# A change to a kernel

A Trainium2 kernel in Tile for eight cores. Each change is traced through the code before it is run; then its result is given, and at the end why.

## The inputs

From the reference program:

~~~python
D_MODEL = 2048
BATCH = 1
SEQ = 256
DEPTH = 1
GRID_W = 64
CTX_LEN = 256
EPS = 1e-6
M_HEADS = 8
M_HEAD_DIM = 128
M_WIDTH = M_HEADS * M_HEAD_DIM
M_CHUNK = 128
CONV_K = 5
F_BIAS_LO = 3.0
F_BIAS_HI = 6.0
A_HEADS = 8
A_HALF_DIM = 64
A_V_DIM = 2 * A_HALF_DIM
A_WIDTH = A_HEADS * A_V_DIM
Q_BLOCK = 128
ROPE_BASE = 10000.0
P_HEADS = 8
N_KEYS = 128
N_EXPERTS = N_KEYS * N_KEYS
P_KEY_DIM = 256
P_TOPK = 16
TOKEN_BLOCK = 128
IN_SIZES = (M_WIDTH, M_WIDTH, M_WIDTH, M_WIDTH, 4 * M_HEADS, A_WIDTH, A_WIDTH, A_WIDTH, D_MODEL, D_MODEL)
P_IN = sum(IN_SIZES)
GATE_OFFSET = 4 * M_WIDTH
kernel_name = 'hybrid_mlstm_diffattn_peer_dit_layer'
_drawn_inputs = setup_float32
def setup_float32(seed: int = 0) -> dict:
    key = jax.random.key(0)
    ks = jax.random.split(key, 24)
    f32 = jnp.float32
    D = D_MODEL
    def nrm(k, shape, scale):
        return jax.random.normal(k, shape, f32) * scale
    f_bias = np.zeros((P_IN,), np.float32)
    f_lin = np.linspace(F_BIAS_LO, F_BIAS_HI, M_HEADS, dtype=np.float32)
    f_bias[GATE_OFFSET + M_HEADS:GATE_OFFSET + 2 * M_HEADS] = f_lin
    f_bias[GATE_OFFSET + 3 * M_HEADS:GATE_OFFSET + 4 * M_HEADS] = f_lin
    return {
        'x': nrm(ks[0], (BATCH, SEQ, D), 1.0),
        'c': nrm(ks[1], (BATCH, D), 1.0),
        'ctx': nrm(ks[2], (BATCH, CTX_LEN, D), 1.0),
        'c_ctx': nrm(ks[3], (D,), 1.0),
        'w_mod': nrm(ks[4], (DEPTH, D, 6 * D), 0.5 * D ** -0.5),
        'b_mod': nrm(ks[5], (DEPTH, 6 * D), 0.02),
        'norm1_w': 1.0 + nrm(ks[6], (DEPTH, D), 0.02),
        'w_in': nrm(ks[7], (DEPTH, D, P_IN), D ** -0.5),
        'b_in': nrm(ks[8], (DEPTH, P_IN), 0.02) + jnp.asarray(f_bias),
        'conv_w': nrm(ks[9], (DEPTH, CONV_K, 2 * M_WIDTH), CONV_K ** -0.5),
        'conv_b': nrm(ks[10], (DEPTH, 2 * M_WIDTH), 0.02),
        'm_norm_w': 1.0 + nrm(ks[11], (DEPTH, M_HEADS, M_HEAD_DIM), 0.02),
        'lambdas': nrm(ks[12], (DEPTH, 4, A_HALF_DIM), 0.1),
        'a_norm_w': 1.0 + nrm(ks[13], (DEPTH, A_V_DIM), 0.02),
        'w_pa': nrm(ks[14], (DEPTH, M_WIDTH, D), M_WIDTH ** -0.5),
        'w_pb': nrm(ks[15], (DEPTH, A_WIDTH, D), A_WIDTH ** -0.5),
        'w_out': nrm(ks[16], (DEPTH, D, D), D ** -0.5),
        'norm2_w': 1.0 + nrm(ks[17], (DEPTH, D), 0.02),
        'w_pq': nrm(ks[18], (DEPTH, D, P_HEADS * P_KEY_DIM), D ** -0.5),
        'sub_keys': nrm(ks[19], (DEPTH, P_HEADS, 2, N_KEYS, P_KEY_DIM // 2), (P_KEY_DIM // 2) ** -0.5),
        'expert_u': nrm(ks[20], (DEPTH, N_EXPERTS, D), D ** -0.5),
        'expert_v': nrm(ks[21], (DEPTH, N_EXPERTS, D), (P_HEADS * P_TOPK) ** -0.5),
        'final_norm_w': 1.0 + nrm(ks[22], (D,), 0.02),
    }
def setup_float32(seed=0):
    import zlib
    import numpy as np
    out = dict(_drawn_inputs(seed))
    spreads = {}
    factors = {'b_mod': 3.341,
     'norm1_w': 8.0,
     'conv_b': 30.315,
     'm_norm_w': 8.0,
     'lambdas': 7.283,
     'a_norm_w': 8.0,
     'norm2_w': 8.0,
     'w_pq': 3.797,
     'sub_keys': 3.756,
     'expert_u': 4.238,
     'expert_v': 3.782,
     'final_norm_w': 7.997}
    for name, (base, spread) in spreads.items():
        noise = np.random.default_rng([zlib.crc32(name.encode()), seed]).standard_normal(out[name].shape)
        drawn = base * np.exp(spread * noise) if base else spread * noise
        out[name] = jnp.asarray(drawn.astype(out[name].dtype))
    for name, factor in factors.items():
        out[name] = (out[name] * factor).astype(out[name].dtype)
    return out
def setup_inputs():
    return {k: jnp.asarray(v).astype(jnp.bfloat16) for k, v in setup_float32(0).items()}
~~~

## The kernel

This version passes the check below. Parts that the changes do not touch are left out, as marked.

~~~python
import numpy as np
import ml_dtypes
import concourse.bass as bass
from concourse import mybir
from concourse.kernels.custom_comms.mesh import tile_mesh_allgather_device, tile_mesh_alltoall_device
F = mybir.dt.float32
B = mybir.dt.bfloat16
H = mybir.dt.float16
U32 = mybir.dt.uint32
A = mybir.ActivationFunctionType
OP = mybir.AluOpType
AX = mybir.AxisListType
G8 = [list(range(8))]
# ... lines 14 to 16 left out
def input_shard_spec():
# ... lines 18 to 22 left out
        "sub_keys": (None, ALL, None, None, None),
        "m_norm_w": (None, ALL, None),
        "expert_u": (None, ALL, None),
        "expert_v": (None, ALL, None),
# ... lines 27 to 33 stand in the diff
            c[m * 64 + 32 + j, 128 + m * 64 + j] = -1.0
            c[m * 64 + j, 128 + m * 64 + 32 + j] = 1.0
    c[:, 256:384] = p[:, None] <= p[None, :]
    c[:, 384:512] = p[:, None] >= p[None, :]
# ... lines 38 to 40 left out
    c[:, 896:898] = 1.0
    c[:, 900:902] = 1.0
    for g in range(4):
        for i in range(4):
# ... lines 45 to 55 stand in the diff
    inv = (10000.0 ** (-np.arange(0, 32, 2, dtype=np.float32) / np.float32(32))).astype(np.float32)
# ... lines 57 to 69 stand in the diff
    V, S, P, T, Q = nc.vector, nc.scalar, nc.gpsimd, nc.tensor, nc.sync
    pid = nc.partition_id()
    dbg = dbg or (lambda name, ap: None)
    ins = {k: v[(slice(None),) * len(v.shape)] for k, v in ins.items()}
    x, ctx, w_in, w_mod = ins["x"], ins["ctx"], ins["w_in"], ins["w_mod"]
    cst_b = nc.inline_tensor(_const_bf16(), name="cst_b")
    cst_f = nc.inline_tensor(_const_f32(), name="cst_f")
    KB = 1024
    R1 = 0
    R2 = 80 * KB
    R3 = 146 * KB
    ptr = {"1": R1, "2": R2, "3": R3}
    lim = {"1": R2, "2": R3, "3": 207 * KB}
    import contextlib
    with contextlib.ExitStack() as st:
        pool = st.enter_context(tc.sbuf_pool(name="sb", bufs=1))
        pp = st.enter_context(tc.psum_pool(name="pp", bufs=8))
        first = contextlib.ExitStack()
        first.enter_context(tc.manual_schedule(engines={mybir.EngineType.PE, mybir.EngineType.DVE, mybir.EngineType.Activation}))
        offs = {}
        def at(name, shape, dt, reg, over=None):
            n = int(np.prod(shape[1:])) * {F: 4, B: 2, H: 2, U32: 4}[dt]
            if over is not None:
                o, m = offs[over]
                assert n <= m, (name, over)
                return pool.tile(shape, dt, name=name, tag=name, offset=o)
            o = ptr[reg]
            ptr[reg] = o + (n + 31) // 32 * 32
            offs[name] = (o, n)
            assert ptr[reg] <= lim[reg], (name, reg, ptr[reg], lim[reg])
            return pool.tile(shape, dt, name=name, tag=name, offset=o)
        def ps():
            return pp.tile([128, 512], F, name="ps", tag="ps")
        def bc(ap, shape):
            return ap.broadcast_to(shape)
        def mm(out, l, r, start, stop, **k):
            T.matmul(out, l, r, start=start, stop=stop, **k)
        STG = ptr["3"]
        ptr["3"] += 24 * KB
# ... lines 109 to 115 left out
        def stage(name, shape, dt):
            i = stg_i[0] % 3
            stg_i[0] += 1
            return pool.tile(shape, dt, name=name, tag=name, offset=STG + i * 8 * KB)
        epsT = at("epsT", [128, 1], F, "3")
        V.memset(epsT[:], EPS)
        zeroT = at("zeroT", [128, 1], F, "3")
        V.memset(zeroT[:], 0.0)
        lnT = at("lnT", [128, 1], F, "3")
# ... lines 125 to 131 stand in the diff
            mm(wps[:], warm[:, 0:128], warm[:], True, True)
        S.preload_act_table_set("natural_log_exp_and_others")
        cc = at("cc", [128, 2, 16], B, "2")
        S.dma_start(out=cc[:, 0, :], in_=ins["c"][0].rearrange("(p k) -> p k", p=128))
# ... lines 136 to 143 stand in the diff
        Q.dma_start(out=n1row[:], in_=ins["norm1_w"][:, bass.ds(pid * 256, 256)])
        def load_mod(j, off=None):
            if off is None:
                t = stage(f"wm{j}", [128, 16, 256], B)
            else:
                t = pool.tile([128, 16, 256], B, name=f"wm{j}", tag=f"wm{j}", offset=off)
            Q.dma_start(out=t[:], in_=w_mod[0].rearrange("(p k) f -> p k f", p=128)[:, :, bass.ds(pid * 256 + 2048 * j, 256)])
            return t
        wm0 = load_mod(0)
        wm1 = load_mod(1, R1 + 62 * KB)
        cs = stage("cs", [128, 2, 2048], B)
        Q.dma_start(out=cs[:], in_=ctx[0].rearrange("(a p) f -> p a f", p=128))
        prow = at("prow", [14, 128], B, "2")
        P.dma_start(out=prow[0:5, :], in_=ins["conv_w"][0, :, bass.ds(pid * 128, 128)])
        P.dma_start(out=prow[5:6, :], in_=ins["conv_b"][:, bass.ds(pid * 128, 128)])
        P.dma_start(out=prow[6:11, :], in_=ins["conv_w"][0, :, bass.ds(pid * 128 + 1024, 128)])
        P.dma_start(out=prow[11:12, :], in_=ins["conv_b"][:, bass.ds(pid * 128 + 1024, 128)])
        P.dma_start(out=prow[12:13, :], in_=ins["m_norm_w"][0])
        P.dma_start(out=prow[13:14, :], in_=ins["a_norm_w"])
        lamt = pool.tile([128, 4, 64], B, name="lamt", tag="lamt", offset=R1 + 79 * KB)
        P.dma_start(out=lamt[:].rearrange("p a b -> p (a b)"), in_=ins["lambdas"].rearrange("o a b -> o (a b)").broadcast_to([128, 256]))
        b_in = ins["b_in"]
        brow = at("brow", [1, 1440], B, "2")
        P.dma_start(out=brow[:, 512:896].rearrange("o (a f) -> o a f", a=3), in_=b_in[:, 4128:7200].rearrange("o (a f) -> o a f", a=3)[:, :, bass.ds(pid * 128, 128)])
        P.dma_start(out=brow[:, 0:512].rearrange("o (a f) -> o a f", a=4), in_=b_in[:, 0:4096].rearrange("o (a f) -> o a f", a=4)[:, :, bass.ds(pid * 128, 128)])
        P.dma_start(out=brow[:, 896:1408].rearrange("o (a f) -> o a f", a=2), in_=b_in[:, 7200:11296].rearrange("o (a f) -> o a f", a=2)[:, :, bass.ds(pid * 256, 256)])
        P.dma_start(out=brow[:, 1408:1440], in_=b_in[:, 4096:4128])
        ident = cb[:, 0:128]
        iota = cb[:, 768:896]
# ... lines 173 to 175 left out
        S.activation(ce[:], cF[:], A.Exp, scale=-1.0)
        V.tensor_scalar(ce[:], ce[:], 1.0, None, OP.add)
        V.reciprocal(ce[:], ce[:])
        V.tensor_tensor(cF[:], cF[:], ce[:], OP.mult)
        scT = at("scT", [128, 16, 4], H, "2")
# ... lines 181 to 184 left out
        V.tensor_tensor(lo, cFv, hi, OP.subtract)
        identF = at("identF", [128, 128], F, "3")
        P.tensor_copy(identF[:], ident)
        rotF = at("rotF", [128, 128], F, "2")
        P.tensor_copy(rotF[:], cb[:, 128:256])
        identH = at("identH", [128, 128], H, "3")
        P.tensor_copy(identH[:], ident)
        TFt = at("TF", [128, 640], B, "2")
        TF = TFt[:, :]
        selF = at("selF", [128, 12], F, "2")
        P.tensor_copy(selF[:], cb[:, 904:916])
        blkF = at("blkF", [128, 128], F, "3")
        P.tensor_copy(blkF[:], cb[:, 640:768])
        mskF = at("mskF", [128, 2, 128], F, "2")
        P.tensor_scalar(mskF[:].rearrange("p a b -> p (a b)"), cb[:, 256:512], -BIG, BIG, OP.mult, OP.add)
        def rstd(out, sumsq, n, bias=None):
            S.activation(out, sumsq, A.Ln, scale=1.0 / n, bias=epsT[:])
            S.activation(out, out, A.Exp, scale=-0.5, bias=(bias or zeroT)[:])
        xT = at("xT", [128, 16, 512], F, "2")
# ... lines 204 to 214 stand in the diff
            for a in range(2):
                i = 2 * b + a
                V.tensor_scalar(dh[:, i, :], ident, rs[:, b, a:a + 1], None, OP.mult)
                V.scalar_tensor_tensor(dl[:, i, :], ident, rs[:, b, a:a + 1], dh[:, i, :], OP.mult, OP.subtract)
        def flip_part(b, src, kk, copy):
            pt = ps()
            for e in range(2):
                for a in range(2):
                    o = pt[:, 256 * e + 128 * a:256 * e + 128 * a + 128]
                    l = src[:, a, 256 * kk + 128 * e:256 * kk + 128 * e + 128]
                    mm(o, l, dh[:, 2 * b + a, :], True, False)
                    mm(o, l, dl[:, 2 * b + a, :], False, True)
            copy(xT[:, 2 * kk:2 * kk + 2, 256 * b:256 * b + 256], pt[:].rearrange("p (e t) -> p e t", e=2))
        flip_stats(0, xs)
        for kk in range(8):
            flip_part(0, xs, kk, S.copy if kk % 2 else V.tensor_copy)
        def gemv(ptile, wts, js, width):
            n = len(wts)
            parts = 256 // width
            groups = [(a, h) for a in range(n) for h in range(parts)]
            V.memset(ptile[:, 0:width], 0.0)
            for k in range(16):
                for g, (a, h) in enumerate(groups):
                    mm(ptile[32 * g:32 * g + 4, 0:width], scT[:, k, :], wts[a][:, k, width * h:width * h + width], k == 0, False, tile_position=(0, 32 * g))
            for g, (a, h) in enumerate(groups):
                mm(ptile[32 * g:32 * g + 4, 0:width], cb[0:1, 900:904], bmrow[0:1, js[a], width * h:width * h + width], False, True, tile_position=(0, 32 * g))
        pm = ps()
        gemv(pm, (wm0, wm1), (0, 1), 128)
        rows1 = pool.tile([128, 128], F, name="rows1", tag="rows1", offset=R1 + 72 * KB)
        V.tensor_copy(rows1[:], pm[:, 0:128])
        pmt = ps()
# ... lines 246 to 251 stand in the diff
        V.tensor_copy(m1[:, :, :, 1], pmS[:, 0:4].rearrange("p (c b) -> p c b", b=2))
        for ct in range(2):
            m1_ready = V.tensor_scalar(m1[:, ct, :, 0], pmS[:, 4 + 2 * ct:6 + 2 * ct], 1.0, pmS[:, 8 + ct:9 + ct], OP.add, OP.mult)
        M1 = at("M1", [128, 8, 8], F, "2")
        tile_mesh_allgather_device(tc, M1[:], m1[:].rearrange("p a b c -> p (a b c)"), "R p f -> S p R f", replica_groups=G8)
# ... lines 257 to 263 stand in the diff
            return Q.dma_start(out=t[:], in_=w_in[0].rearrange("(k p) f -> p k f", p=128)[:, :, bass.ds(pid * n + base, n)])
# ... lines 265 to 271 stand in the diff
        Q.dma_start(out=wva[:, :, 0:128], in_=w_in[0].rearrange("(k p) f -> p k f", p=128)[:, :, bass.ds(pid * 128 + 6176, 128)])
        P.tensor_copy(wva[:, :, 128:132], wg[:].rearrange("p k (j h) -> p k j h", h=8)[:, :, :, bass.ds(pid, 1)].rearrange("p k j o -> p k (j o)"))
        load_w("km", 1024, 128)
        load_w("qm", 0, 128)
        load_w("vm", 2048, 128)
        bvrow = at("bvrow", [1, 260], B, "2")
        P.tensor_copy(bvrow[:, 0:128], brow[:, 768:896])
        P.tensor_copy(bvrow[:, 128:132], brow[:, 1408:1440].rearrange("p (j h) -> p j h", h=8)[:, :, bass.ds(pid, 1)].rearrange("p j o -> p (j o)"))
        P.tensor_copy(bvrow[:, 132:260], brow[:, 256:384])
# ... lines 281 to 292 stand in the diff
                P.tensor_scalar(o, xT[:, kt, 256 * b:256 * b + 256], M1v[:, kt, b, 0:1], None, OP.mult)
# ... lines 294 to 330 stand in the diff
                for t_, (nm, ct, b, _) in zip(tl, lst):
                    w_ = wcol[nm][:, k, 128 * ct:128 * ct + 128]
                    mm(t_[:, 0:258], w_, hT[:, k, 258 * b:258 * b + 258], k == 0, False)
                    if prec:
                        mm(t_[:, 0:256], w_, hl[:, k, 256 * b:256 * b + 256], False, False)
            for t_, (_, _, _, bo) in zip(tl, lst):
                mm(t_[:, 256:258], brow[0:1, bo:bo + 128], cb[0:1, 897:899], False, True)
            return tl
        def evac(out, p_):
            V.tensor_scalar(out, p_[:, 0:256], p_[:, 256:257], p_[:, 257:258], OP.add, OP.add)
        kaT = at("kaT", [128, 512], F, "6")
        qaT = at("qaT", [128, 256], F, "6")
        raw = at("raw", [128, 2, 256], F, "6")
        def rope(dst, src):
            pr = ps()
            mm(pr[:, 0:256], rotF[:], src, True, True)
            V.tensor_tensor(dst, src, cf[:, 0:256], OP.mult)
            V.tensor_tensor(src, pr[:, 0:256], cf[:, 256:512], OP.mult)
            V.tensor_tensor(dst, dst, src, OP.add)
        def rope_rot(src):
            pr = ps()
            mm(pr[:, 0:256], rotF[:], src, True, True)
            return pr
        def rope_fin(dst, src, pr):
# ... lines 355 to 376 stand in the diff
                off = 258 * (tt // 2) + 128 * (tt % 2)
                for k in range(16):
                    mm(pt[:, 0:n], hT[:, k, off:off + 128], w_[:, k, :], k == 0, False)
                mm(pt[:, 0:n], cf[0:4, 512 + 128 * (tt // 2):640 + 128 * (tt // 2)], srow[:], False, True)
                yield tt, pt
        va = at("va", [128, 4, 128], H, "6")
        Pm = [at(f"Pm{i}", [128, 2, 512], F, "6") for i in range(2)]
        At = [at(f"At{i}", [128, 512], H, "6") for i in range(2)]
        AtT = [at(f"AtT{i}", [128, 4, 128], H, "6") for i in range(2)]
# ... lines 386 to 388 left out
        ydT = at("ydT", [128, 256], H, "6")
        ossq = at("ossq", [128, 4], F, "6")
        YD = at("YD", [128, 8, 256], H, "6")
        def att_scores(tt):
            z = zz[tt]
            for m in range(2):
                sp = ps()
                mm(sp[:], qaT[64 * m:64 * m + 64, 128 * tt:128 * tt + 128], kaT[64 * m:64 * m + 64, :], True, True)
                mx = z[:, m:m + 1]
                V.reduce_max(mx, sp[:], AX.X)
                V.tensor_scalar(mx, mx, -0.125, None, OP.mult)
                S.activation(Pm[tt][:, m, :], sp[:], A.Exp, bias=mx, scale=0.125, accum_out=z[:, 2 + m:3 + m])
            V.reciprocal(z[:, 4:6], z[:, 2:4])
            V.tensor_tensor(z[:, 5:6], z[:, 5:6], nlam[:], OP.mult)
            V.tensor_scalar(Pm[tt][:, 1, :], Pm[tt][:, 1, :], z[:, 5:6], None, OP.mult)
            V.scalar_tensor_tensor(At[tt][:], Pm[tt][:, 0, :], z[:, 4:5], Pm[tt][:, 1, :], OP.mult, OP.add)
        def att_flip(tt):
            tp = ps()
            tpH = tp[:].bitcast(H)
            for s in range(4):
                T.transpose(tpH[:, 128 * s:128 * s + 128], At[tt][:, 128 * s:128 * s + 128], identH[:])
            S.copy(AtT[tt][:].rearrange("p a b -> p (a b)"), tpH[:, 0:512])
        def att_pv(tt):
            op_ = ps()
            for s in range(4):
                mm(op_[:, 0:128], AtT[tt][:, s, :], va[:, s, :], s == 0, s == 3)
            V.tensor_copy(oU[:, tt, :], op_[:, 0:128])
            S.activation(At[tt][:, 0:128], op_[:, 0:128], A.Square, accum_out=ossq[:, tt:tt + 1])
# ... lines 417 to 420 left out
        def att_send():
            tp = ps()
            for tt in range(2):
                T.transpose(tp[:, 128 * tt:128 * tt + 128], oN[:, tt, :], identF[:])
            V.tensor_scalar(ydT[:], tp[:, 0:256], pcol[:, 13:14], None, OP.mult)
            dbg("ydT", ydT[:])
            tile_mesh_allgather_device(tc, YD[:], ydT[:], "R p f -> S p R f", replica_groups=G8)
        kp = at("kp", [128, 2, 260], H, "6")
        qp = at("qp", [128, 260], H, "6")
        vm = at("vm", [128, 4, 129], H, "6")
        gt = at("gt", [128, 4, 4], F, "2")
# ... lines 432 to 452 stand in the diff
        ig = gt[:].rearrange("p t (d q) -> p t d q", q=2)[:, :, :, 0]
        u = at("u", [128, 2, 512], F, "2", "Pm1")
        cm = at("cm", [128, 2, 512], F, "2")
# ... lines 456 to 458 left out
        offs["kqr"] = (offs["kaT"][0], 5 * KB)
        D = at("D", [128, 2, 4, 256], H, "2", "kqr")
        def ml_logs():
            V.scalar_tensor_tensor(gl[:], fg, -1.0, fg, OP.mult, OP.min)
            S.activation(gl[:], gl[:], A.Exp)
            S.activation(gl[:], gl[:], A.Ln, bias=onesF[:, 0:1])
            V.tensor_scalar(nl[:], fg, 0.0, -1.0, OP.min, OP.mult)
            V.tensor_tensor(nl[:], nl[:], gl[:], OP.add)
        gs = at("gs", [128, 4, 8], H, "2")
        def ml_cum():
            V.tensor_copy(gs[:, :, 0:2], nl[:])
            V.tensor_tensor(gs[:, :, 2:4], nl[:], gs[:, :, 0:2], OP.subtract)
            V.tensor_copy(gs[:, :, 4:6], ig)
            V.tensor_tensor(gs[:, :, 6:8], ig, gs[:, :, 4:6], OP.subtract)
            pf = ps()
            for i, tt in enumerate((2, 3, 0, 1)):
                for w in (0, 2):
                    mm(pf[:, 128 * i:512], bc(gs[:, tt, w:w + 1], [128, 128]), TF[:, 0:512 - 128 * i], i == 0 and w == 0, False)
            for i, tt in enumerate((2, 3, 0, 1)):
                for w in (4, 6):
                    mm(pf[:, 128 * i:128 * i + 128], bc(gs[:, tt, w:w + 1], [128, 128]), ident, False, i == 3 and w == 6)
            S.copy(u[:, 0, :], pf[:])
            V.tensor_tensor_scan(cm[:, 0, :], u[:, 0, :], u[:, 0, :], -BIG, OP.max, OP.max)
            pb = ps()
            for i in (3, 2, 1, 0):
                for w in (1, 3):
                    mm(pb[:, 0:128 * i + 128], bc(gs[:, i, w:w + 1], [128, 128]), TF[:, 128 + 128 * (3 - i):640], i == 3 and w == 1, False)
            for i in range(4):
                for w in (5, 7):
                    mm(pb[:, 128 * i:128 * i + 128], bc(gs[:, i, w:w + 1], [128, 128]), ident, False, i == 3 and w == 7)
            S.copy(u[:, 1, :], pb[:])
            V.tensor_tensor_scan(cm[:, 1, ::-1], u[:, 1, ::-1], u[:, 1, ::-1], -BIG, OP.max, OP.max)
        def ml_cols():
            pc = ps()
            for d in range(2):
                for j in range(4):
                    mm(pc[:, 4 * d + j:4 * d + j + 1], u[0:1, d, 128 * j:128 * j + 128], onesF[0:1, 0:1], True, True)
                for j in range(2):
                    lo_ = 256 * (1 - d) + 128 * j
                    mm(pc[:, 8 + 2 * d + j:9 + 2 * d + j], cm[0:1, d, lo_:lo_ + 128], onesF[0:1, 0:1], True, True)
            V.tensor_copy(col[:], pc[:, 0:12])
            for d in range(2):
                lo_ = 256 * (1 - d)
                V.tensor_tensor(cmd[:, d, :, :], cm[:, d, lo_:lo_ + 256].rearrange("p (a b) -> p a b", a=2), bc(mskF[:, d:d + 1, :], [128, 2, 128]), OP.add)
        def dexp(d, s, t0, n, src, ucol):
            S.activation(D[:, d, s, t0:t0 + n], src, A.Exp, bias=col[:, ucol:ucol + 1], scale=-1.0)
        def ml_decay():
# ... lines 506 to 515 left out
            V.tensor_tensor(enm[:, 0, :], col[:, 2:4], col[:, 8:10], OP.subtract)
            V.tensor_tensor(enm[:, 1, :], col[:, 4:6], col[:, 10:12], OP.subtract)
            V.tensor_tensor(enm[:], enm[:], ig[:, 0:2, :].rearrange("p t d -> p d t"), OP.subtract)
            S.activation(enm[:], enm[:], A.Exp)
# ... lines 520 to 523 left out
        hj = at("hj", [128, 128], H, "2")
        def ml_mul():
            spx, spc = ps(), ps()
            for s in range(4):
                o = (spx if s < 2 else spc)[:, 256 * (s % 2):256 * (s % 2) + 256]
                mm(o, kmT[:, 128 * s:128 * s + 128], qmT[:], True, True)
# ... lines 530 to 534 left out
        def ml_num():
            for d in range(2):
                pnd = ps()
                for tt in range(2):
                    lst = [2, 3] + ([0, 1][:tt + 1] if d == 0 else [0, 1][tt:])
                    for n_, s in enumerate(lst):
                        mm(pnd[:, 129 * tt:129 * tt + 129], D[:, d, s, 128 * tt:128 * tt + 128], vm[:, s, :], n_ == 0, n_ == len(lst) - 1)
# ... lines 542 to 544 left out
                V.reciprocal(hr[:, d, :], hr[:, d, :])
                for tt in range(2):
                    if d == 0:
                        V.tensor_scalar(hf[:, tt, :], pnd[:, 129 * tt:129 * tt + 128], hr[:, d, tt:tt + 1], None, OP.mult)
                    else:
                        V.scalar_tensor_tensor(hf[:, tt, :], pnd[:, 129 * tt:129 * tt + 128], hr[:, d, tt:tt + 1], hf[:, tt, :], OP.mult, OP.add)
            for tt in range(2):
                S.activation(hj[:], hf[:, tt, :], A.Square, accum_out=hss[:, tt:tt + 1])
# ... lines 553 to 555 left out
        zb = at("zb", [128, 256], F, "2")
        ymT = at("ymT", [128, 256], H, "2")
        offs["Pm"] = (offs["Pm0"][0], 8 * KB)
        YM = at("YM", [128, 8, 256], H, "2", "Pm0")
        def ml_send():
            tp = ps()
            for tt in range(2):
                T.transpose(tp[:, 128 * tt:128 * tt + 128], hf[:, tt, :], identF[:])
            V.scalar_tensor_tensor(ymT[:], tp[:, 0:256], pcol[:, 12:13], zb[:], OP.mult, OP.mult)
            dbg("ymT", ymT[:])
            tile_mesh_allgather_device(tc, YM[:], ymT[:], "R p f -> S p R f", replica_groups=G8)
        sg = at("sg", [128, 2, 2, 256], F, "2")
        def gate_proj(gi, nm):
# ... lines 569 to 576 stand in the diff
        att_scores(0)
        att_scores(1)
        ml_logs()
        for b, p_ in enumerate(proj((("km", 0, 0, 128), ("km", 0, 1, 128)))):
            evac(kp[:, b, 2:258], p_)
        ml_cum()
        att_flip(0)
        (p_,) = proj((("qm", 0, 0, 0),))
        evac(qp[:, 2:258], p_)
        att_pv(0)
# ... lines 587 to 592 stand in the diff
            if tt == 0:
                att_pv(1)
                att_norm()
            if tt == 1:
                conv(qmT[:], lambda j: qp[:, j:j + 256], 0, 256, 0)
# ... lines 598 to 616 stand in the diff
        wpa = at("wpa", [128, 8, 256], B, "3")
        after(Q.dma_start(out=wpa[:], in_=ins["w_pa"][0].rearrange("(r p) f -> p r f", p=128)), m1_ready)
        wpb = at("wpb", [128, 8, 256], B, "3")
        Q.dma_start(out=wpb[:], in_=ins["w_pb"][0].rearrange("(r p) f -> p r f", p=128))
        ptr["1"] = R1
        uT = [pool.tile([128, 8, 4, 32, 2], B, name=f"uT{i}", tag=f"uT{i}", offset=R1 + 4 * KB * i) for i in range(16)]
        ptr["1"] = R1 + 64 * KB
# ... lines 624 to 632 left out
        for i, nm in enumerate(("norm2_w", "final_norm_w")):
            src = ins[nm].flatten() if nm == "norm2_w" else ins[nm]
            for a in range(4):
                Q.dma_start(out=rowb[32 * a:32 * a + 32, i, :], in_=src[512 * a:512 * a + 512].unsqueeze(0).broadcast_to([32, 512]))
        skt = at("skt", [128, 2, 128], B, "3")
        Q.dma_start(out=skt[:], in_=ins["sub_keys"][0, 0].rearrange("a n d -> n a d"))
        def branch(w_, y_):
            p_ = ps()
            for ct in range(2):
                for r in range(8):
                    mm(p_[:, 256 * ct:256 * ct + 256], w_[:, r, 128 * ct:128 * ct + 128], y_[:, r, :], r == 0, r == 7)
            return p_
        pbk = branch(wpb, YD)
        ml_send()
# ... lines 647 to 655 stand in the diff
            X = pool.tile([128, 2, 2048], B, name=f"X{c}", tag=f"X{c}", offset=STG + (1 + c % 2) * 8 * KB)
            for a in range(4):
                Q.dma_start(
                    out=X[32 * a:32 * a + 32].rearrange("i e (b f) -> i e b f", b=4),
                    in_=ins["expert_u"][0, 256 * c:256 * c + 256, 512 * a:512 * a + 512].rearrange("(e b i) f -> i e b f", e=2, b=4),
                )
            return X
        def u_flip(c, X):
            for e in range(2):
                V.transpose(uT[2 * c + e][:].rearrange("p c b i q -> p (c b i q)").bitcast(U32).rearrange("p (c b i) -> p b c i", c=8, b=4), X[:, e, :].bitcast(U32))
# ... lines 666 to 668 left out
        second.close()
        third = contextlib.ExitStack()
        third.enter_context(tc.manual_schedule(engines={mybir.EngineType.PE, mybir.EngineType.DVE, mybir.EngineType.Activation}))
        xu = u_load(4)
        sgf = sg[:].rearrange("p g c t -> p g (c t)")
        mg = at("mg", [128, 2, 256], H, "3")
        V.tensor_tensor(sgf[:, 1, :], pbk[:], sgf[:, 1, :], OP.mult)
        V.tensor_tensor(sgf[:, 0, :], pa[:], sgf[:, 0, :], OP.mult)
        V.tensor_tensor(mg[:].rearrange("p c t -> p (c t)"), sgf[:, 0, :], sgf[:, 1, :], OP.add)
        dbg("mg", mg[:])
        SB = at("SB", [128, 8, 512], H, "3")
        ptr["2"] = R2
        vt = [pool.tile([128, 2048], B, name=f"v{i}", tag=f"v{i}", offset=R2 + 4 * KB * i) for i in range(16)]
        RB = pool.tile([128, 8, 512], H, name="RB", tag="RB", offset=R2 + 56 * KB)
        HR = pool.tile([128, 8, 2, 8, 32], H, name="HR", tag="HR", offset=R1 + 72 * KB)
        GA = pool.tile([128, 16, 256], B, name="GA", tag="GA", offset=STG)
        SBh = SB[:].rearrange("p s f -> p (s f)").rearrange("p (h s f) -> p h s f", h=2, s=8)
        def spread(h, po, RBh):
            for n, p_ in enumerate(po):
                o = SBh[:, h, 2 * n:2 * n + 2, :].rearrange("p s f -> p (s f)")
                (S.copy if n % 2 else V.tensor_copy)(o, p_[:])
            tile_mesh_alltoall_device(tc, RBh[:, h], SBh[:, h], replica_groups=G8)
        def gathered(h, RBh):
            py = ps()
            for r in range(8):
                mm(py[:, 0:256], identH[:], RBh[:, h, r, :], r == 0, r == 7)
# ... lines 695 to 697 left out
        for h in range(2):
            po = [ps() for _ in range(4)]
            for s in range(8):
                for ct in range(2):
                    for q in range(4):
                        c0 = 512 * q + 256 * h
                        mm(po[s // 2][32 * q:32 * q + 32, 256 * (s % 2):256 * (s % 2) + 256], mg[:, ct, 32 * s:32 * s + 32], wo[:, ct, c0:c0 + 256], ct == 0, ct == 1, tile_position=(0, 32 * q))
            spread(h, po, RB1)
        for h in range(2):
            hs = slice(256 * h, 256 * h + 256)
            V.tensor_tensor(x1[:, hs], gathered(h, RB1), MB[:, 0, hs], OP.mult)
            V.tensor_tensor(x1[:, hs], x1[:, hs], xr[:, hs], OP.add)
        dbg("x1", x1[:])
        sq = at("sq", [128, 512], H, "3")
        xss = at("xss", [128, 4], F, "3")
        def rms_rows(src, k, sq):
            S.activation(sq[:], src, A.Square, accum_out=xss[:, k:k + 1])
            pr = ps()
            mm(pr[:, 0:1], blkF[:], xss[:, k:k + 1], True, True)
            rstd(xss[:, k + 1:k + 2], pr[:, 0:1], 2048.0)
# ... lines 718 to 720 left out
        V.scalar_tensor_tensor(h2[:], x1[:], r2, MB[:, 1, :], OP.mult, OP.mult)
        ptr["4"], lim["4"] = offs["wpa"][0], offs["wpa"][0] + 8 * KB
        h2h = at("h2h", [128, 512], H, "4")
        V.tensor_tensor(h2h[:], h2[:], MB[:, 2, :], OP.add)
        h2t = at("h2t", [128, 8, 32, 2], H, "4")
        V.transpose(h2t[:].rearrange("p c t b -> p (c t b)").bitcast(U32), h2h[:].bitcast(U32))
        h2s = at("h2s", [128, 2, 8, 32], H, "4")
        hs_copy = V.tensor_copy(h2s[:].rearrange("p b c t -> p c t b"), h2t[:])
        tile_mesh_allgather_device(tc, HR[:].rearrange("p r b c t -> p r (b c t)"), h2s[:].rearrange("p b c t -> p (b c t)"), "R p f -> S p R f", replica_groups=G8)
        dbg("HR", HR[:])
# ... lines 731 to 737 left out
        third.close()
        st.enter_context(tc.manual_schedule(engines={mybir.EngineType.PE}))
# ... lines 740 to 742 left out
        tp = ps()
        tpB = tp[:].bitcast(B)
        for a in range(2):
            T.transpose(tpB[:, 128 * a:128 * a + 128], skt[:, a, :], ident)
        V.tensor_copy(skT[:].rearrange("p a n -> p (a n)"), tpB[:, 0:256])
        qh = at("qh", [128, 2, 2, 256], H, "4")
        for a in range(2):
            pq = ps()
            for k in range(16):
                mm(pq[:, 0:256], wpq[:, k // 2, k % 2, 128 * a:128 * a + 128], hk(k // 2, k % 2), k == 0, k == 15)
            S.copy(qh[:, 0, a, :], pq[:, 0:256])
            V.tensor_tensor(qh[:, 1, a, :], pq[:, 0:256], qh[:, 0, a, :], OP.subtract)
# ... lines 755 to 760 left out
        for tt in range(2):
            pS = ps()
# ... lines 763 to 784 left out
        for tt in range(2):
# ... lines 786 to 802 left out
        def ustage(lo, hi_):
            for i2 in range(lo, hi_):
# ... lines 805 to 809 left out
                g_ = S.activation(GA[:, 2 * i2:2 * i2 + 2, :].rearrange("p e t -> p (e t)"), pu[:], A.Gelu)
# ... lines 811 to 820 left out
        for tt in range(2):
            for a in range(3):
                dst = (tr[0:16, 256 * a + 128 * tt:256 * a + 128 * tt + 128] if a < 2 else tr2[0:16, 128 * tt:128 * tt + 128])
# ... lines 824 to 862 left out
        for h in range(2):
            po = [ps() for _ in range(4)]
            for i in range(16):
                for s in range(8):
                    for q in range(4):
                        c0 = 512 * q + 256 * h
# ... lines 869 to 885 left out
~~~

## The check

Each version is built for the chip and then run in the instruction-level simulator with its race detector on. The run must end, and the outputs must be finite and agree with the reference within bounds. A version can fail by a data race, a semaphore race, a deadlock, NaN or inf, wrong values, a read of memory that it has not written, or a refusal by the build. The simulator fills memory that was never written with NaN and refuses most reads of bytes that still belong to an earlier tile. Tile gives a tile its slot at its first write; tiles of one tag take their slots in the order in which the code first writes them, while other ready work may be reordered; a deadlock over slots is found when the kernel is built.

## Change 1, to the kernel above

~~~diff
--- before.py
+++ after.py
@@ -27,7 +27,7 @@
     }
 def _const_bf16():
     p = np.arange(128)
-    c = np.zeros((128, 1664), np.float32)
+    c = np.zeros((128, 1696), np.float32)
     c[:, 0:128] = np.eye(128)
     for m in range(2):
         for j in range(32):
@@ -45,11 +45,12 @@
             c[32 * g + i, 904 + 2 * g + i % 2] = 1.0
         c[32 * g, 912 + g] = 1.0
         c[32 * g + 2, 912 + g] = 1.0
+        c[g, 920 + 32 * g:952 + 32 * g] = 1.0
     c[0, 916] = 1.0
     c[0, 918] = 1.0
-    c[:, 1024:1152] = p[:, None] <= p[None, :]
-    c[:, 1152:1536] = 1.0
-    c[:, 1536:1664] = p[:, None] >= p[None, :]
+    c[:, 1056:1184] = p[:, None] <= p[None, :]
+    c[:, 1184:1568] = 1.0
+    c[:, 1568:1696] = p[:, None] >= p[None, :]
     return c.astype(ml_dtypes.bfloat16)
 def _const_f32():
     t = np.arange(256)
@@ -57,13 +58,11 @@
     ang = np.concatenate([(t // 64)[:, None].astype(np.float32) * inv, (t % 64)[:, None].astype(np.float32) * inv], axis=-1)
     cs = np.cos(ang.astype(np.float32)).T
     sn = np.sin(ang.astype(np.float32)).T
-    c = np.zeros((128, 908), np.float32)
+    c = np.zeros((128, 768), np.float32)
     c[:, 0:256] = np.tile(cs, (4, 1))
     c[:, 256:512] = np.tile(sn, (4, 1))
     c[0:2, 512:640] = 1.0
     c[2:4, 640:768] = 1.0
-    for g in range(4):
-        c[g, 780 + 32 * g:780 + 32 * g + 32] = 1.0
     return c
 def _build(tc, ins, outs, dbg=None):
     nc = tc.nc
@@ -125,7 +124,7 @@
         V.memset(lnT[:], float(np.log(0.8)))
         onesF = at("onesF", [128, 4], F, "3")
         V.memset(onesF[:], 1.0)
-        warm = pool.tile([128, 512], B, name="warm", tag="warm", offset=R1)
+        warm = pool.tile([128, 512], B, name="warm", tag="warm", offset=R1 + 78 * KB)
         V.memset(warm[:], 0.0)
         wps = ps()
         for _ in range(20):
@@ -136,8 +135,8 @@
         S.dma_start(out=cc[:, 1, :], in_=ins["c_ctx"].rearrange("(p k) -> p k", p=128))
         xs = stage("xs", [128, 2, 2048], B)
         Q.dma_start(out=xs[:], in_=x[0].rearrange("(a p) f -> p a f", p=128))
-        cb = at("cb", [128, 920], B, "3")
-        S.dma_start(out=cb[:], in_=cst_b[:, 0:920])
+        cb = at("cb", [128, 1048], B, "3")
+        S.dma_start(out=cb[:], in_=cst_b[:, 0:1048])
         bmrow = at("bmrow", [1, 6, 256], B, "2")
         Q.dma_start(out=bmrow[:], in_=ins["b_mod"].rearrange("o (j f) -> o j f", j=6)[:, :, bass.ds(pid * 256, 256)])
         n1row = at("n1row", [1, 256], B, "2")
@@ -204,11 +203,11 @@
         ptr["6"], lim["6"] = offs["xT"][0], offs["xT"][0] + 32 * KB
         ss = at("ss", [128, 2, 2], F, "2")
         rs = at("rs", [128, 2, 2], F, "2")
-        dh = pool.tile([128, 4, 128], B, name="dh", tag="dh", offset=R1 + 70 * KB)
-        dl = pool.tile([128, 4, 128], B, name="dl", tag="dl", offset=R1 + 71 * KB)
+        dh = pool.tile([128, 4, 128], B, name="dh", tag="dh", offset=R1 + 30 * KB)
+        dl = pool.tile([128, 4, 128], B, name="dl", tag="dl", offset=R1 + 31 * KB)
         def flip_stats(b, src):
-            j1 = pool.tile([128, 2048], B, name=f"ja{b}", tag=f"ja{b}", offset=R1 + (46 + 8 * b) * KB)
-            j2 = pool.tile([128, 2048], B, name=f"jb{b}", tag=f"jb{b}", offset=R1 + (50 + 8 * b) * KB)
+            j1 = pool.tile([128, 2048], B, name=f"ja{b}", tag=f"ja{b}", offset=R1 + (32 + 38 * b) * KB)
+            j2 = pool.tile([128, 2048], B, name=f"jb{b}", tag=f"jb{b}", offset=R1 + (36 + 38 * b) * KB)
             S.activation(j1[:], src[:, 0, :], A.Square, accum_out=ss[:, b, 0:1])
             V.scalar_tensor_tensor(j2[:], src[:, 1, :], 1.0, src[:, 1, :], OP.mult, OP.mult, accum_out=ss[:, b, 1:2])
             rstd(rs[:, b, :], ss[:, b, :], 2048.0)
@@ -246,6 +245,9 @@
         mm(pmt[:, 0:8], rows1[:, :], selF[:, 0:8], True, True)
         for ct in range(2):
             mm(pmt[:, 8 + ct:9 + ct], n1row[0:1, 128 * ct:128 * ct + 128], cb[0:1, 896:897], True, True)
+        wps = ps()
+        for _ in range(10):
+            mm(wps[:], warm[:, 0:128], warm[:], True, True)
         pmS = at("pmS", [128, 10], F, "2")
         V.tensor_copy(pmS[:], pmt[:, 0:10])
         m1 = at("m1", [128, 2, 2, 2], F, "2")
@@ -257,7 +259,7 @@
         M1v = M1[:].rearrange("p r (a b c) -> p (r a) b c", a=2, b=2)
         dbg("M1", M1[:])
         wcol = {}
-        cf = at("cf", [128, 908], F, "2")
+        cf = at("cf", [128, 768], F, "2")
         def load_w(nm, base, n):
             t = at("w_" + nm, [128, 16, n], B, "1")
             wcol[nm] = t
@@ -265,7 +267,7 @@
         load_w("ka", 5152, 128)
         after(load_w("qa", 4128, 128), m1_ready)
         after(P.dma_start(out=cf[:], in_=cst_f[:, :]), m1_ready)
-        P.dma_start(out=TFt[:], in_=cst_b[:, 1024:1664])
+        P.dma_start(out=TFt[:], in_=cst_b[:, 1056:1696])
         wg = at("wg", [128, 16, 32], B, "1")
         after(Q.dma_start(out=wg[:], in_=w_in[0].rearrange("(k p) f -> p k f", p=128)[:, :, 4096:4128]), m1_ready)
         wva = at("wva", [128, 16, 132], B, "1")
@@ -281,12 +283,14 @@
         load_w("zm", 3072, 128)
         load_w("ga", 7200, 256)
         load_w("gb", 9248, 256)
+        flip_stats(1, cs)
         hT = at("hT", [128, 16, 516], H, "1")
         hl = at("hl", [128, 16, 512], H, "1")
         hTv = hT[:].rearrange("p k (b f) -> p k b f", b=2)
-        flip_stats(1, cs)
         V.tensor_copy(hTv[:, :, :, 256], M1v[:, :, :, 1])
         V.tensor_tensor(hTv[:, :, :, 257], M1v[:, :, :, 1], hTv[:, :, :, 256], OP.subtract)
+        shc = at("shc", [128, 16, 4], H, "2")
+        P.tensor_copy(shc[:].rearrange("p k (b f) -> p k b f", b=2), hTv[:, :, :, 256:258])
         def scale(b, kt):
             o = hT[:, kt, 258 * b:258 * b + 256]
             if b and kt % 2:
@@ -294,37 +298,6 @@
             else:
                 S.activation(o, xT[:, kt, 256 * b:256 * b + 256], A.Copy, scale=M1v[:, kt, b, 0:1])
             V.scalar_tensor_tensor(hl[:, kt, 256 * b:256 * b + 256], xT[:, kt, 256 * b:256 * b + 256], M1v[:, kt, b, 0:1], o, OP.mult, OP.subtract)
-        for kk in range(8):
-            flip_part(1, cs, kk, S.copy)
-            scale(0, 2 * kk)
-            scale(0, 2 * kk + 1)
-        for kt in range(16):
-            scale(1, kt)
-        shc = at("shc", [128, 16, 4], H, "2")
-        P.tensor_copy(shc[:].rearrange("p k (b f) -> p k b f", b=2), hTv[:, :, :, 256:258])
-        pc0 = ps()
-        mm(pc0[:, 0:14], prow[:, :], cb[0:14, 0:14], True, True)
-        pcol = at("pcol", [128, 14], F, "2")
-        V.tensor_copy(pcol[:], pc0[:, 0:14])
-        ncb = at("ncb", [128, 2], F, "2")
-        cdg = at("cdg", [128, 10, 128], H, "2")
-        dbg("hT", hT[:])
-        V.tensor_scalar(ncb[:, 0:1], pcol[:, 5:6], -1.0, None, OP.mult)
-        V.tensor_scalar(ncb[:, 1:2], pcol[:, 11:12], -1.0, None, OP.mult)
-        for j in range(10):
-            jj = j if j < 5 else j + 1
-            V.tensor_scalar(cdg[:, j, :], ident, pcol[:, jj:jj + 1], None, OP.mult)
-        lamp = pool.tile([128, 2, 64], F, name="lamp", tag="lamp", offset=R1 + 79 * KB + 512)
-        V.tensor_tensor(lamp[:], lamt[:].rearrange("p (a b) c -> p a b c", b=2)[:, :, 0, :], lamt[:].rearrange("p (a b) c -> p a b c", b=2)[:, :, 1, :], OP.mult)
-        lam2 = at("lam2", [128, 2], F, "2")
-        V.tensor_reduce(lam2[:], lamp[:], AX.X, OP.add)
-        S.activation(lam2[:], lam2[:], A.Exp)
-        nlam = at("nlam", [128, 1], F, "2")
-        V.tensor_scalar(nlam[:], lam2[:, 0:1], lam2[:, 1:2], 0.2, OP.subtract, OP.add)
-        V.tensor_scalar(nlam[:], nlam[:], -1.0, None, OP.mult)
-        first.close()
-        second = contextlib.ExitStack()
-        second.enter_context(tc.manual_schedule(engines={mybir.EngineType.PE}))
         def proj(lst, prec=False):
             tl = [ps() for _ in lst]
             for k in range(16):
@@ -355,22 +328,36 @@
             V.tensor_tensor(dst, src, cf[:, 0:256], OP.mult)
             V.tensor_tensor(src, pr[:, 0:256], cf[:, 256:512], OP.mult)
             V.tensor_tensor(dst, dst, src, OP.add)
-        pk0, pq0 = proj((("ka", 0, 0, 640), ("qa", 0, 0, 512)), True)
+        def proj_step(t_, w, ct, b, bo, k, prec):
+            w_ = wcol[w][:, k, 128 * ct:128 * ct + 128]
+            mm(t_[:, 0:258], w_, hT[:, k, 258 * b:258 * b + 258], k == 0, False)
+            if prec:
+                mm(t_[:, 0:256], w_, hl[:, k, 256 * b:256 * b + 256], False, False)
+            if k == 15:
+                mm(t_[:, 256:258], brow[0:1, bo:bo + 128], cb[0:1, 897:899], False, True)
+        pk0 = ps()
+        for kk in range(8):
+            scale(0, 2 * kk)
+            scale(0, 2 * kk + 1)
+            flip_part(1, cs, kk, S.copy)
+            for k in (2 * kk, 2 * kk + 1):
+                proj_step(pk0, "ka", 0, 0, 640, k, True)
+        for kt in range(16):
+            scale(1, kt)
+        first.close()
+        second = contextlib.ExitStack()
+        second.enter_context(tc.manual_schedule(engines={mybir.EngineType.PE}))
+        (pq0,) = proj((("qa", 0, 0, 512),), True)
         evac(raw[:, 0, :], pk0)
         evac(raw[:, 1, :], pq0)
         (pk1,) = proj((("ka", 0, 1, 640),), True)
-        pr0, pr1 = rope_rot(raw[:, 0, :]), rope_rot(raw[:, 1, :])
-        rope_fin(kaT[:, 0:256], raw[:, 0, :], pr0)
-        rope_fin(qaT[:], raw[:, 1, :], pr1)
         evac(kaT[:, 256:512], pk1)
-        dbg("qaT", qaT[:])
-        dbg("kaT", kaT[:])
         def vproj(w_, n, boff, nm):
             psr = ps()
             for k in range(16):
                 mm(psr[0:4, 0:n], shc[:, k, :], w_[:, k, :], k == 0, False)
             mm(psr[0:4, 0:n], cb[0:1, 916:920], bvrow[0:1, boff:boff + n], False, True)
-            srow = at("srow" + nm, [4, n], F, "6")
+            srow = at("srow" + nm, [4, n], F, "2")
             V.tensor_copy(srow[:], psr[0:4, 0:n])
             for tt in range(4):
                 pt = ps()
@@ -432,21 +419,25 @@
         kmT = at("kmT", [128, 512], H, "2")
         qmT = at("qmT", [128, 256], H, "2")
         th = at("th", [128, 512], F, "6")
+        cx = at("cx", [128, 512], F, "6")
         P.memset(kp[:], 0.0)
         P.memset(qp[:], 0.0)
         P.memset(vm[:, :, 128:129], 1.0)
-        def sigm(dst, src):
-            S.activation(dst, src, A.Exp, scale=-1.0)
-            V.tensor_scalar(dst, dst, 1.0, None, OP.add)
-            V.reciprocal(dst, dst)
+        def sigm(dst, tmp):
+            S.activation(tmp, dst, A.Abs)
+            S.activation(tmp, tmp, A.Exp, scale=-1.0)
+            S.activation(tmp, tmp, A.Ln, bias=onesF[:, 0:1])
+            V.scalar_tensor_tensor(tmp, dst, 0.0, tmp, OP.min, OP.subtract)
+            return tmp
         def conv(dst, srcf, c0, n, ci):
             pcv = ps()
             for j in range(5):
                 mm(pcv[:, 0:n], cdg[:, 5 * ci + j, :], srcf(j), j == 0, j == 4)
-            S.activation(th[:, 0:n], pcv[:, 0:n], A.Exp, bias=ncb[:, ci:ci + 1], scale=-1.0)
-            V.tensor_scalar(th[:, 0:n], th[:, 0:n], 1.0, None, OP.add)
-            V.reciprocal(th[:, 0:n], th[:, 0:n])
-            V.scalar_tensor_tensor(dst, pcv[:, 0:n], pcol[:, c0 + 5:c0 + 6], th[:, 0:n], OP.add, OP.mult)
+            x_ = cx[:, 0:n]
+            S.activation(x_, pcv[:, 0:n], A.Identity, bias=pcol[:, c0 + 5:c0 + 6])
+            t_ = sigm(x_, th[:, 0:n])
+            S.activation(t_, t_, A.Exp)
+            V.tensor_tensor(dst, x_, t_, OP.mult)
         gl = at("gl", [128, 4, 2], F, "2")
         nl = at("nl", [128, 4, 2], F, "2")
         fg = gt[:].rearrange("p t (d q) -> p t d q", q=2)[:, :, :, 1]
@@ -569,8 +560,30 @@
             for ct in range(2):
                 (p_,) = proj(((nm, ct, 0, 896 + 256 * gi + 128 * ct),))
                 evac(sg[:, gi, ct, :], p_)
-            sigm(sg[:, gi, :, :], sg[:, gi, :, :])
+            g_ = sg[:, gi, :, :].rearrange("p c t -> p (c t)")
+            S.activation(g_, sigm(g_, th[:]), A.Exp)
+        pc0 = ps()
+        mm(pc0[:, 0:14], prow[:, :], cb[0:14, 0:14], True, True)
+        pcol = at("pcol", [128, 14], F, "2")
+        V.tensor_copy(pcol[:], pc0[:, 0:14])
+        cdg = at("cdg", [128, 10, 128], H, "2")
+        dbg("hT", hT[:])
+        for j in range(10):
+            jj = j if j < 5 else j + 1
+            V.tensor_scalar(cdg[:, j, :], ident, pcol[:, jj:jj + 1], None, OP.mult)
+        lamp = pool.tile([128, 2, 64], F, name="lamp", tag="lamp", offset=R1 + 79 * KB + 512)
+        V.tensor_tensor(lamp[:], lamt[:].rearrange("p (a b) c -> p a b c", b=2)[:, :, 0, :], lamt[:].rearrange("p (a b) c -> p a b c", b=2)[:, :, 1, :], OP.mult)
+        lam2 = at("lam2", [128, 2], F, "2")
+        V.tensor_reduce(lam2[:], lamp[:], AX.X, OP.add)
+        S.activation(lam2[:], lam2[:], A.Exp)
+        nlam = at("nlam", [128, 1], F, "2")
+        V.tensor_scalar(nlam[:], lam2[:, 0:1], lam2[:, 1:2], 0.2, OP.subtract, OP.add)
+        V.tensor_scalar(nlam[:], nlam[:], -1.0, None, OP.mult)
         for tt, pt in vproj(wva, 132, 0, "a"):
+            if tt == 0:
+                pr0, pr1 = rope_rot(raw[:, 0, :]), rope_rot(raw[:, 1, :])
+                rope_fin(kaT[:, 0:256], raw[:, 0, :], pr0)
+                rope_fin(qaT[:], raw[:, 1, :], pr1)
             V.tensor_copy(gt[:, tt, :], pt[:, 128:132])
             S.copy(va[:, tt, :], pt[:, 0:128])
         dbg("gt", gt[:])
@@ -587,6 +600,18 @@
         att_flip(1)
         ml_cols()
         ml_decay()
+        pm2 = ps()
+        gemv(pm2, [load_mod(2), load_mod(4), load_mod(3), load_mod(5, R1)], (2, 4, 3, 5), 256)
+        rows2 = at("rows2", [128, 256], F, "2", "cdg")
+        V.tensor_copy(rows2[:], pm2[:, 0:256])
+        pm3 = ps()
+        mm(pm3[0:4, 0:256], selF[:, 8:12], rows2[:], True, True)
+        offs["cdg2"] = (offs["cdg"][0] + KB, KB)
+        m2 = at("m2", [4, 2, 256], H, "2", "cdg2")
+        V.tensor_copy(m2[:, 0, :], pm3[0:4, 0:256])
+        V.tensor_tensor(m2[:, 1, :], pm3[0:4, 0:256], m2[:, 0, :], OP.subtract)
+        M2 = pool.tile([4, 8, 2, 256], H, name="M2", tag="M2", offset=R1 + 8 * KB)
+        tile_mesh_allgather_device(tc, M2[:].rearrange("p r a f -> p r (a f)"), m2[:].rearrange("p a f -> p (a f)"), "R p f -> S p R f", replica_groups=G8)
         conv(kmT[:], lambda j: kp[:, :, j:j + 256], 6, 512, 1)
         for tt, pt in vproj(wcol["vm"], 128, 132, "m"):
             S.copy(vm[:, tt, 0:128], pt[:, 0:128])
@@ -598,19 +623,8 @@
         att_send()
         (p_,) = proj((("zm", 0, 0, 384),))
         evac(zb[:], p_)
-        sigm(zb[:], zb[:])
+        S.activation(zb[:], sigm(zb[:], th[:, 0:256]), A.Exp)
         ml_mul()
-        pm2 = ps()
-        gemv(pm2, [load_mod(2), load_mod(4), load_mod(3), load_mod(5, R1)], (2, 4, 3, 5), 256)
-        rows2 = at("rows2", [128, 256], F, "2", "cdg")
-        V.tensor_copy(rows2[:], pm2[:, 0:256])
-        pm3 = ps()
-        mm(pm3[0:4, 0:256], selF[:, 8:12], rows2[:], True, True)
-        offs["cdg2"] = (offs["cdg"][0] + KB, KB)
-        m2 = at("m2", [4, 256], F, "2", "cdg2")
-        V.tensor_copy(m2[:], pm3[0:4, 0:256])
-        M2 = pool.tile([4, 8, 256], F, name="M2", tag="M2", offset=R1 + 8 * KB)
-        tile_mesh_allgather_device(tc, M2[:], m2[:], "R p f -> S p R f", replica_groups=G8)
         gate_proj(0, "ga")
         ml_num()
         gate_proj(1, "gb")
@@ -647,9 +661,10 @@
         MB = at("MB", [128, 4, 512], F, "3")
         for g in range(4):
             pr = ps()
-            for q in range(4):
-                mm(pr[32 * q:32 * q + 32, :], cf[0:4, 780 + 32 * g:812 + 32 * g], M2[:, 2 * q:2 * q + 2, :].rearrange("p r f -> p (r f)"), True, True, tile_position=(0, 32 * q))
-            V.tensor_copy(MB[:, g, :], pr[:])
+            for w in range(2):
+                for q in range(4):
+                    mm(pr[32 * q:32 * q + 32, :], cb[0:4, 920 + 32 * g:952 + 32 * g], M2[:, 2 * q:2 * q + 2, w, :], w == 0, w == 1, tile_position=(0, 32 * q))
+            (V.tensor_copy if g == 1 else S.copy)(MB[:, g, :], pr[:])
         V.scalar_tensor_tensor(MB[:, 1, :], MB[:, 1, :], 1.0, rowb[:, 0, :], OP.add, OP.mult)
         dbg("MB", MB[:])
         def u_load(c):
~~~

### Trace

1. The hunks in order.
 - `_const_bf16`: 1664 to 1696 columns, selector at 920, triangle blocks shifted by 32.
 - `_const_f32`: 908 to 768 columns.
 - `warm` moves to R1+78 KB.
 - `cb` becomes 1048 wide.
 - `dh`/`dl` move to R1+30/31 KB; `ja`/`jb` move to 32/36 KB (b=0) and 70/74 KB (b=1).
 - Ten more warm matmuls go into a new `ps()`.
 - `cf` becomes 768 wide; the TF source becomes 1056:1696.
 - `flip_stats(1)` moves ahead of `hT`; `shc` moves earlier.
 - The flip loop is fused with the `pk0` projection; the `pcol`/`cdg`/`nlam` block moves down; the rope work moves into `vproj`; `srow` moves to region 2.
 - `sigm` and `conv` are rewritten; `cx` is new and `ncb` goes.
 - The gemv/`rows2`/`m2`/`M2` block moves from after `ml_mul()` to before `conv(kmT...)`, and M2 becomes an fp16 pair.
 - MB is formed in two passes from `cb`.

2. Constants. `cb` loads `cst_b[:, 0:1048]`; the selector for g=3 is `c[3, 1016:1048]`, so it just fits. The triangles stand at 1056:1184, 1184:1568 and 1568:1696, 640 columns in all, equal to TFt. `cf` keeps its last used column, 767. The only printed reader at or above 768 was the MB matmul, which now reads `cb`. Consistent.

3. Region 1 map, in bytes: ka 0–4096, qa –8192, wg –9216, wva –13440, km –17536, qm –21632, vm –25728, zm –29824, ga –38016, gb –46208, hT –62720, hl –79104. `warm` at 79872–80896 touches neither hl nor lamt (80896). `jb1` is 75776–79872 and ends exactly at warm. rows1 (73728–74240) lies under `ja1`, but its reader, the `pmt` matmul, is written earlier. No clash that needs a late reader.

4. Does `dh` (30720–31744) inside `ga` hang anything? `load_w("ga")` is written before `flip_stats(1)` writes `dh[:, 2:4]`, so the load must hold off until the last flip matmul has read dh and dl. Its issuer is the sync queue, outside the manual schedule, and neither the flips nor the `ka` steps read ga. The wait can end: the flips need only cs, dh, dl and PSUM, which `S.copy` empties.

5. `hl` against `ja1`/`jb1`: `flip_stats(1)` now comes in full before the first `scale`, so Vector and Scalar finish with the scratch before hl's first write. In the fused loop, trip kk=0 does scale(0,0), scale(0,1), flip_part(1,0), then `proj_step` for k=0,1, which reads hT and hl columns of b=0 just written; kk=7 ends with k=15 and the bias matmul. `hTv[..., 256]` and `[..., 257]` are written before the loop. `pk0` holds one of eight banks and each flip takes one. It runs through.

6. Region 6: is there room for `cx`? kaT, qaT and raw make 5120; va 1024; Pm 8192; At 2048; AtT 2048; ydT, ossq and YD 4640; kp, qp and vm 2656; th 2048; cx 2048. That is 29824, with oU, oN and the statistics tiles in lines left out. If those are two fp32 [128,2,128] tiles and small columns, the total stays near 31.9 KB of 32 KB. The lines are unprinted, so no fault is claimed.

7. `sigm`: `tmp` becomes ln(1+exp(-|x|)), then min(x,0) minus that, the log of the sigmoid; Exp follows. Callers pass 512 or 256 columns of `th`, matching the shapes. `conv` adds `pcol` to the sum in `x_`, then multiplies by the sigmoid. The values are right. `pcol` and `cdg` are written before any conv.

8. The moved gemv block, in printed order:
 `ml_decay()`, `gemv(pm2, ...)`, `rows2 = at("rows2", [128, 256], F, "2", "cdg")`, `V.tensor_copy(rows2[:], pm2[:, 0:256])`, `mm(pm3[0:4, 0:256], selF[:, 8:12], rows2[:], ...)`, the `m2` copies, the gather, then `conv(kmT[:], ..., 6, 512, 1)`.
 load_mod(5, R1) covers ka and qa, whose projections are already written. M2 covers 8192–16384, that is wg, wva and part of km, all read earlier. Those are sound.

9. Is `cdg` finished when `rows2` takes its bytes? `cdg` is [128,10,128] fp16, 2560 bytes per partition: diagonals j=0..9 of 256 bytes each. `rows2` is 1024 bytes, over j=0..3; `m2` at cdg+1 KB is 1024 bytes, over j=4..7. The readers are in `conv`: `mm(pcv[:, 0:n], cdg[:, 5 * ci + j, :], ...)`. `conv(kmT..., 1)` reads j=5..9 and `conv(qmT..., 0)`, called at tt==1 of the `vm` vproj, reads j=0..4. Both are written after `rows2`. At its old place the block followed both. So the overlay now precedes the last readers of the tile beneath.

10. What does that make of the schedule? A tile is released when all its accessors are done, so `rows2`'s first write waits for cdg's release, which waits for both convs' matmuls. `second` is `manual_schedule(engines={PE})`, so TensorE keeps the written order: the `pm3` matmul reading rows2 stands ahead of conv(kmT)'s first matmul. The cycle is: rows2 copy → cdg release → conv matmuls → `pm3` matmul in PE order → rows2 copy. Unlike step 4, the waiter here feeds a matmul that stands ahead of the matmuls it waits for, on the same queue. No reordering on Vector or the queues can cut it.

11. The remaining places. MB: the lhsT is `cb[0:4, ...]`, four rows; the rhs is M2 over [4, 2, 256], 512 columns, one bank; w=0 starts and w=1 stops per 32-partition quadrant. The high and low fp16 parts sum back. The extra `wps` is written and never read, which costs a bank turn. rope inside tt==0 reads `raw` written by `evac` earlier, and kaT is complete before `att_scores`.

12. Weighing. Steps 2–8 and 11 show no earlier certain fault. Step 9's overlay is certain on every schedule; were the tile waits absent it would surface as a read of another tile's bytes, or wrong conv values, but slot waiting turns it into a cycle. The forecast is a deadlock over slots, found while the kernel is built, between `rows2` and `cdg`.

Verdict before the run: it deadlocks (chance of passing: 4 in 100).

### Result

The version deadlocked.

~~~text
concourse.bass_interp.DeadlockException: Deadlock detected!
Tile rows2_1124 (needed by I-1125, InstTensorCopy from kernel.py::606) is waiting for a slot of tag 'rows2' (without tag= or offset=, a tile's tag is its name) of pool 'sb' (bufs=1); live tiles on the bytes of that tag's free slots: cdg_736.
Tile uT2_1441 (needed by I-1559, InstStreamTranspose from kernel.py::680) is waiting for a slot of tag 'uT2' (without tag= or offset=, a tile's tag is its name) of pool 'sb' (bufs=1); live tiles on the bytes of that tag's free slots: M2_1131.
Tile uT3_1442 (needed by I-1560, InstStreamTranspose from kernel.py::680) is waiting for a slot of tag 'uT3' (without tag= or offset=, a tile's tag is its name) of pool 'sb' (bufs=1); live tiles on the bytes of that tag's free slots: M2_1131.
Tile X3_1568 (needed by I-1569, InstDMACopy from kernel.py::673) is waiting for a slot of tag 'X3' (without tag= or offset=, a tile's tag is its name) of pool 'sb' (bufs=1); live tiles on the bytes of that tag's free slots: X1_1554.
Tile X4_1595 (needed by I-1596, InstDMACopy from kernel.py::673) is waiting for a slot of tag 'X4' (without tag= or offset=, a tile's tag is its name) of pool 'sb' (bufs=1); live tiles on the bytes of that tag's free slots: X2_1561.
Tile uT5_1444 (needed by I-1567, InstStreamTranspose from kernel.py::680) is waiting for a slot of tag 'uT5' (without tag= or offset=, a tile's tag is its name) of pool 'sb' (bufs=1); live tiles on the bytes of that tag's free slots: w_vm_407.
If tiles on the same bytes must be live at the same time, give one of them other bytes, for example with offset= or a larger ring window.
Core 0, ins I-1127, InstMatmult from kernel.py::105 deadlocked waiting for instruction I-1125, InstTensorCopy from kernel.py::606 to complete in instruction I-1127
Core 0, ins I-1129, InstTensorCopy from kernel.py::611 deadlocked waiting for instruction I-1127, InstMatmult from kernel.py::105 to complete in instruction I-1129
[cut]
~~~

## Trying a fix

Steps 9 and 10 found it: `rows2_1124` waits for `cdg_736`, and matmul I-1127, the `pm3` read, waits for copy I-1125 ahead of the convs on TensorE. `rows2` and `m2` need other bytes; `hl`, read last by the `pk1` projection, supplies them.

~~~diff
--- before.py
+++ after.py
@@ -603,10 +603,9 @@
         pm2 = ps()
         gemv(pm2, [load_mod(2), load_mod(4), load_mod(3), load_mod(5, R1)], (2, 4, 3, 5), 256)
-        rows2 = at("rows2", [128, 256], F, "2", "cdg")
+        rows2 = pool.tile([128, 256], F, name="rows2", tag="rows2", offset=R1 + 75 * KB)
         V.tensor_copy(rows2[:], pm2[:, 0:256])
         pm3 = ps()
         mm(pm3[0:4, 0:256], selF[:, 8:12], rows2[:], True, True)
-        offs["cdg2"] = (offs["cdg"][0] + KB, KB)
-        m2 = at("m2", [4, 2, 256], H, "2", "cdg2")
+        m2 = pool.tile([4, 2, 256], H, name="m2", tag="m2", offset=R1 + 76 * KB)
         V.tensor_copy(m2[:, 0, :], pm3[0:4, 0:256])
         V.tensor_tensor(m2[:, 1, :], pm3[0:4, 0:256], m2[:, 0, :], OP.subtract)
~~~

The two tiles fill 76800 to 78848 of region 1, inside `hl` (62720 to 79104), whose printed readers all stand before the gemv, so no wait turns back through the convs. `HR` takes these bytes only after the `M2` gather. The `uT2`, `uT3`, `uT5` and `X` waits should go with the first. What remains is a left-out tile there, region 6, or the new sigmoid values, none of which has run yet. Chance of passing: 80 in 100.

The patched version passed the check.

The run confirms that the two tiles on `hl`'s bytes break the cycle and that nothing else fails in the simulator; the patched version was not run on a chip. The patch cures the fault and keeps the block early. `HR` now also waits for `m2`'s last use. By the printed lines `w_qm`'s bytes, read last by the `qm` projection, would serve too. The forecast's "none of which has run yet" is false for region 6's room: `at` had already asserted `ptr[reg] <= lim[reg]`.

## Why change 1 failed

The rule is in the message: a first write waits for the live tile on its bytes. Such a wait must not depend on work that stands behind the waiter's own consumer on an engine held in written order, as TensorE is under `second`. Before the change the overlay stood after `ml_mul()`, so both convs' reads of `cdg` came first.

On a chip. The build stops while the instructions are being ordered, so no program exists and nothing reaches a chip.

The trace in hindsight. The forecast was right: steps 9 and 10 named the overlay and the cycle, and the message bears out both.

Step 6 is false in "near 31.9 KB of 32 KB". Its 29824 bytes plus two assumed tiles of 1024 give 31872 of 32768, the small columns aside, which is 31.1 by the code's `KB = 1024`. That step also rested on left-out lines for `oU` and `oN`. That `cx` fits was settled by the first run: the assert in `at` had passed before the build reached the deadlock.

The patched version's pass also settles for the simulator the doubts of steps 3, 4, 5, 7 and 11, whose lines stay unchanged.

To carry over. When a block is moved earlier, list each tile it lays over another tile's bytes and look for users of the tile beneath that are now written after its first write. Such a user only delays that write, as in step 4, unless it in turn depends on the write. It can do so through data, or when the write itself or a consumer of the new tile stands ahead of it on an engine held in written order; then the slot wait becomes a cycle.
